# A change to a kernel

A Trainium2 kernel in Tile for eight cores. Each change is traced through the code before it is run; then its result is given, and at the end why.

## The inputs

From the reference program:

~~~python
D_MODEL = 1024
BATCH = 1
SEQ = 512
DEPTH = 1
PLE_DIM = 256
ROPE_THETA = 500000.0
EPS = 1e-6
NEG_INF = -1e30
MIX_WIDTH = D_MODEL
MLA_V_DIM = 64
MLA_NOPE_DIM = 64
MLA_ROPE_DIM = 32
MLA_QK_DIM = MLA_NOPE_DIM + MLA_ROPE_DIM
MLA_WIDTH = MIX_WIDTH // 2
MLA_HEADS = MLA_WIDTH // MLA_V_DIM
MLA_Q_RANK = 3 * D_MODEL // 8
MLA_KV_RANK = 4 * MLA_V_DIM
Q_BLOCK = 128
DIL_HEAD_DIM = 64
DIL_WIDTH = MIX_WIDTH - MLA_WIDTH
DIL_HEADS = DIL_WIDTH // DIL_HEAD_DIM
DIL_ROT_DIM = DIL_HEAD_DIM // 4
DIL_PATTERNS = ((128, 1), (512, 4), (2048, 16))
IN_SPLITS = (MLA_Q_RANK, MLA_KV_RANK, MLA_ROPE_DIM, DIL_WIDTH, DIL_WIDTH, DIL_WIDTH)
IN_WIDTH = sum(IN_SPLITS)
PEER_KEYS = 128
PEER_EXPERTS = PEER_KEYS * PEER_KEYS
PEER_HEADS = 8
PEER_QDIM = 128
PEER_HALF = PEER_QDIM // 2
PEER_TOPK = 16
PEER_CHUNK = 128
kernel_name = "hybrid_mla_dilswa_peer_encoder"
_first_inputs = setup_float32
_narrow_inputs = setup_float32
~~~

The reference program's inputs, by name, type and shape, before any split over the cores:

~~~text
x: bfloat16 [1, 512, 1024]
p: bfloat16 [1, 1, 512, 256]
g_mix: bfloat16 [1, 1024]
w_in: bfloat16 [1, 1024, 2208]
g_cq: bfloat16 [1, 384]
w_uq: bfloat16 [1, 384, 768]
g_ckv: bfloat16 [1, 256]
w_ukv: bfloat16 [1, 256, 1024]
g_out_mla: bfloat16 [1, 512]
g_out_dil: bfloat16 [1, 512]
w_out: bfloat16 [1, 1024, 1024]
g_ffn: bfloat16 [1, 1024]
w_peer_q: bfloat16 [1, 1024, 1024]
peer_keys1: bfloat16 [1, 128, 64]
peer_keys2: bfloat16 [1, 128, 64]
peer_u: bfloat16 [1, 16384, 1024]
peer_v: bfloat16 [1, 16384, 1024]
g_ple: bfloat16 [1, 1024]
w_ple_gate: bfloat16 [1, 1024, 1024]
w_ple_proj: bfloat16 [1, 256, 1024]
g_final: bfloat16 [1024]
~~~

## The kernel

This version passes the check below. Parts that the changes do not touch are left out, as marked.

~~~python
import numpy as np
import ml_dtypes
import concourse.bass as bass
from concourse import mybir
BF = mybir.dt.bfloat16
HF = mybir.dt.float16
F32 = mybir.dt.float32
I32 = mybir.dt.int32
ACT = mybir.ActivationFunctionType
ALU = mybir.AluOpType
AX = mybir.AxisListType
EPS = 1e-6
ALL = ("core_a", "core_b", "hbm")
GROUPS = [list(range(8))]
NEG = -30000.0
def input_shard_spec():
    return {
# ... lines 18 to 20 left out
        "w_peer_q": (None, None, ALL),
# ... lines 22 to 25 left out
def _mult(d):
    d = np.abs(d)
    c = (d <= 64).astype(np.float32)
    c += ((d % 4 == 0) & (d <= 256)).astype(np.float32)
    c += (d % 16 == 0).astype(np.float32)
    return c
def _rope_t(seq, rot):
    inv = 500000.0 ** (-np.arange(0, rot, 2, dtype=np.float32) / rot)
    ang = (np.arange(seq, dtype=np.float32)[:, None] * inv[None, :].astype(np.float32)).T
    c, s = np.cos(ang), np.sin(ang)
    return np.concatenate([c, c], 0), np.concatenate([-s, s], 0)
def kernel(tc, ins, outs):
    nc = tc.nc
    out = outs[0]
    bf = ml_dtypes.bfloat16
    pidx = np.arange(128)
    def pack(parts):
        cols, offs, o = [], {}, 0
        for nm, a in parts:
            a = np.ascontiguousarray(a).view(np.uint16).reshape(128, -1)
            cols.append(a)
            offs[nm] = (o, o + a.shape[1])
            o += a.shape[1]
        return np.concatenate(cols, 1).view(bf), offs, o
    pm = np.zeros((128, 96), np.float16)
    pd = np.zeros((128, 128), np.float16)
    for j in range(32):
        pm[64 + (j + 16) % 32, 64 + j] = 1
# ... lines 54 to 60 stand in the diff
    cm, sm = _rope_t(512, 32)
    cd, sd = _rope_t(512, 16)
    qs = 96.0 ** -0.5
# ... lines 64 to 72 stand in the diff
    NCAND = code.size
    sel = (pidx[:, None] % 16 == np.arange(16)[None, :]).astype(bf)
    cc_, offc, ncol = pack([("code", np.tile(code.astype(np.int32), (128, 1))),
                            ("sel", sel)])
    cc_d = nc.inline_tensor(cc_, name="c_c")
    ropeo = np.stack([np.concatenate([cm[:, 64 * c:64 * c + 64], sm[:, 64 * c:64 * c + 64]], 1) for c in range(8)])
    ropeo_d = nc.inline_tensor(ropeo.astype(np.float32), name="c_ro")
    x, w_in, out_t = ins["x"], ins["w_in"], out
    order = {mybir.EngineType.PE, mybir.EngineType.Activation, mybir.EngineType.DVE}
    with (tc.sbuf_pool(name="cst", bufs=1) as cp, tc.psum_pool(name="psum", bufs=1) as pp,
          tc.manual_schedule(engines=order)):
        nc.scalar.preload_act_table_set("natural_log_exp_and_others")
        SYNC = mybir.DependencyInfo(mybir.DependencyClass.Sync, mybir.DependencyReason.SCHED_ONLY)
        def ps(shape, dt, tag, name):
            return pp.tile(shape, dt, tag=tag, bufs={"mm": 4, "tr": 2, "u": 2}[tag], name=name)
        uT = cp.tile([128, 16, 8, 128], BF, name="uT")
        vsb = cp.tile([128, 16, 1024], BF, name="vsb")
        wq = cp.tile([128, 8, 128], BF, name="wq")
        wpl = cp.tile([128, 8, 1024], BF, name="wpl")
        cat = cp.tile([128, na], BF, name="cat")
        cct = cp.tile([128, ncol], BF, name="cct")
        gmix = cp.tile([128, 8], F32, name="gmix")
        gcol = cp.tile([128, 37], F32, name="gcol")
        hT = cp.tile([128, 8, 64], F32, name="hT")
        xnT = cp.tile([128, 8, 64], HF, name="xnT")
        pproj = cp.tile([128, 8, 64], F32, name="pproj")
        halves = cp.tile([128, 128], BF, name="halves")
        ones = cp.tile([128, 128], BF, name="ones")
        iotaM = cp.tile([128, 128, 16], BF, name="iotaM")
        iotai = cp.tile([128, 128], I32, name="iotai")
        iotar = cp.tile([128, 16, 16], BF, name="iotar")
        epst = cp.tile([128, 4], F32, name="epst")
        one = cp.tile([128, 1], F32, name="one")
        nc.vector.memset(one[:], 1.0)
        EPSC = {1024: 0, 384: 1, 256: 2, 512: 3}
        for n, c in EPSC.items():
            nc.vector.memset(epst[:, c:c + 1], n * EPS)
        def a_(nm, dt=BF):
            o0, o1 = offa[nm]
            return cat[:, o0:o1].bitcast(dt) if dt != BF else cat[:, o0:o1]
        def c_(nm, dt=BF):
            o0, o1 = offc[nm]
            return cct[:, o0:o1].bitcast(dt) if dt != BF else cct[:, o0:o1]
        def stat_r(dst, parts, n, ssp, nm):
            for i, (lh, a) in enumerate(parts):
                nc.tensor.matmul(ssp, lhsT=lh, rhs=a, start=(i == 0), stop=(i == len(parts) - 1))
            nc.scalar.activation(dst, ssp, ACT.Ln, bias=epst[:, EPSC[n]:EPSC[n] + 1])
            nc.scalar.activation(dst, dst, ACT.Exp, scale=-0.5)
        def bc(ap, k):
            return ap.unsqueeze(1).broadcast_to([128, k, ap.shape[-1]])
        def gb(cols, t):
            return cols.unsqueeze(2).broadcast_to([128, cols.shape[-1], t])
        with tc.sbuf_pool(name="front", bufs=1) as fp:
            xo = fp.tile([64, 1024], BF, name="xo")
# ... lines 127 to 132 stand in the diff
                out=wc[:, 2 * q:2 * q + 2, :],
                in_=w_in[0, 256 * q:256 * q + 256, 0:672].rearrange("(k p) c -> p k c", p=128)) for q in range(4)]
            pid = nc.scalar.partition_id()
# ... lines 136 to 144 left out
            bg = []
            def bload(o, i):
                d = nc.sync.dma_start(out=o, in_=i)
                if len(bg) >= 4:
                    tc.add_manual_dep(d.ins, bg[-4].ins.name, SYNC, reason="few loads in flight")
                bg.append(d)
# ... lines 151 to 159 stand in the diff
            nc.gpsimd.memset(dcs[0:64, 0, :], 0.125)
            nc.gpsimd.memset(dcs[64:128, 0, :], 1.0)
# ... lines 162 to 169 stand in the diff
            nc.vector.memset(wur[:, :, 0:64], 0.0)
            wukv = fp.tile([128, 2, 128], BF, name="wukv")
            bload(wukv[:], ins["w_ukv"][0, :, :].rearrange("(k p) c -> p k c", p=128))
            nc.sync.dma_start(out=rms[64:96, :, :].rearrange("p a c -> p (a c)"), in_=rm_d[:, :])
            gload(grow[24:32, 0:64], "g_out_mla", 64)
            gload(grow[24:32, 64:128], "g_out_dil", 64)
            gload(grow[0:8, :], "g_ffn", 128)
# ... lines 177 to 207 stand in the diff
            nc.vector.memset(halves[:], 0.0)
            nc.vector.memset(halves[0:64, 0:64], 1.0)
            nc.vector.memset(halves[64:128, 64:128], 1.0)
            dum = fp.tile([128, 512], BF, name="dum")
            nc.gpsimd.memset(dum[:], 0.0)
            def warm(n):
                w = ps([128, 512], F32, "u", f"warm{len(warmed)}")
                warmed.append(w)
                for _ in range(n):
                    nc.tensor.matmul(w[:], lhsT=ones[:], rhs=dum[:], start=True, stop=True)
            warmed = []
            csend = fp.tile([128, 6, 64], HF, name="csend")
            nc.vector.memset(csend[:, 5, :], 0.0)
            vd = fp.tile([128, 4, 128], HF, name="vd")
            nc.vector.memset(vd[:, :, 0:64], 1.0)
            vm = fp.tile([128, 4, 128], HF, name="vm")
            nc.vector.memset(vm[:, :, 64:128], 1.0)
# ... lines 225 to 230 stand in the diff
            sq = fp.tile([128, 8, 64], BF, tag="sq", bufs=2, name="sq0")
            xraw = fp.tile([128, 8, 64], BF, name="xraw")
            nc.vector.tensor_copy(xraw[:], tp[:])
            nc.vector.tensor_tensor(sq[:], xraw[:], xraw[:], ALU.mult)
            xg = fp.tile([128, 8, 64], F32, tag="xg", bufs=2, name="xg0")
            nc.vector.tensor_tensor(xg[:], xraw[:], gb(gmix[:], 64), ALU.mult)
            r0 = fp.tile([128, 64], F32, name="r0")
            ssp = ps([128, 64], F32, "u", "ss0")
            stat_r(r0[:], [(ones[:], sq[:, k, :]) for k in range(8)], 1024, ssp[:], "0")
            xoT = fp.tile([128, 8, 64], HF, name="xoT")
            xodone = nc.vector.tensor_tensor(xoT[:], xg[:], bc(r0[:], 8), ALU.mult)
            for d in wcl[2:]:
                tc.add_manual_dep(d.ins, xodone.ins.name, SYNC, reason="behind the broadcast of x")
            X0 = cp.tile([128, 8, 8, 64], HF, name="X0", tag="XT")
            with tc.collective(replica_groups=GROUPS, shared_outs=[X0[:]], sems=1, stream="x") as cc:
                inc = cc.remote_dma_broadcast_einops(
                    X0[:], xoT[:], remote_sem=cc.sems[0], repeat="R p k f -> S p k R f")
                cc.wait_inc(cc.sems[0], inc, acquire=[X0[:]])
            warm(10)
            nc.gpsimd.iota(iotaM[:], pattern=[[1, 128], [0, 16]], base=0, channel_multiplier=0,
                           allow_small_or_imprecise_dtypes=True)
# ... lines 252 to 262 stand in the diff
            def head(masked, nm):
                hd = Head()
                hd.masked, hd.nm = masked, nm
                hd.PT = fp.tile([128, 4, 4, 128], HF, name="PT" + nm)
                hd.P, hd.d = {}, {}
                return hd
            def score(hd, i):
                S = ps([128, 512], F32, "mm", f"S{hd.nm}{i}")
                nc.tensor.matmul(S[:], lhsT=hd.q[:, 128 * i:128 * i + 128], rhs=hd.k[:, :], start=True,
                                 stop=not hd.masked)
# ... lines 273 to 278 stand in the diff
                if hd.masked:
                    nc.scalar.activation(P[:], S[:], ACT.Exp, bias=m[:])
                else:
                    d = fp.tile([128, 1], F32, tag="d", name=f"d{hd.nm}{i}", bufs=4)
                    nc.scalar.activation(P[:], S[:], ACT.Exp, bias=m[:], accum_out=d[:])
                    hd.d[i] = d
                hd.P[i] = P
            def scale(hd, i):
                d, P = hd.d[i], hd.P[i]
                nc.vector.reciprocal(d[:], d[:])
                nc.vector.tensor_scalar(P[:], P[:], d[:], None, ALU.mult)
            def turn(hd, i):
                pt = ps([128, 4, 128], HF, "tr", f"pt{hd.nm}{i}")
                for kt in range(4):
                    nc.tensor.transpose(pt[:, 3 - kt, :], hd.P[i][:, 128 * kt:128 * kt + 128], identh)
                if hd.masked:
                    nc.vector.tensor_tensor(
                        hd.PT[:, :, i, :], pt[:],
                        t1[:, 128 * i:128 * i + 512].rearrange("p (a b) -> p a b", a=4), ALU.mult)
# ... lines 298 to 304 stand in the diff
                                     start=(kt == 0), stop=(kt == 3))
            def denom(hd, osl, dsl):
                hd.rec = fp.tile([128, 512], F32, name="rec" + hd.nm, tag="r" + hd.nm)
                nc.scalar.activation(hd.rec[osl, :], hd.O[dsl, :], ACT.Ln)
                nc.scalar.activation(hd.rec[osl, :], hd.rec[osl, :], ACT.Exp, scale=-1.0)
            def settle(hd, osl):
                nc.vector.tensor_tensor(osend[osl, :], hd.O[osl, :], hd.rec[osl, :], ALU.mult)
# ... lines 312 to 318 stand in the diff
                    nc.vector.tensor_scalar(uT[:, e, :, :].bitcast(I32), tpu[:].bitcast(I32), 0, None, ALU.bitwise_or)
            D, M = head(True, "d"), head(False, "m")
            D.v, M.v = vd, vm
            qkp = ps([128, 512], F32, "mm", "qkp")
# ... lines 323 to 325 left out
            qks = fp.tile([128, 512], HF, name="qks")
            nc.scalar.copy(qks[:], qkp[:])
            vps = ps([128, 4, 64], F32, "mm", "vdps")
            def vproj(i):
                for k in range(8):
                    nc.tensor.matmul(vps[:, i, :], lhsT=X0[:, k, 2 * i:2 * i + 2, :].rearrange("p a b -> p (a b)"),
                                     rhs=wd[:, k, 128:192], start=(k == 0), stop=(k == 7))
            vproj(0)
            qkr = ps([128, 512], F32, "mm", "qkr")
            nc.tensor.matmul(qkr[:], lhsT=a_("pd", HF), rhs=qks[:], start=True, stop=True)
            ra = fp.tile([128, 512], HF, tag="ra", name="ra_d")
            rb = fp.tile([128, 512], HF, tag="rb", name="rb_d")
            nc.vector.tensor_tensor(ra[:], qks[:], dcs[:, 0, :], ALU.mult)
            nc.vector.tensor_tensor(rb[:], qkr[:], dcs[:, 1, :], ALU.mult)
            D.q = fp.tile([64, 512], HF, name="qdT")
# ... lines 341 to 349 stand in the diff
                    if c < 5:
                        nc.tensor.matmul(ct[:, c, :], lhsT=wc[:, k, 128 * c:128 * c + 128], rhs=xoT[:, k, :],
                                         start=(k == 0), stop=(k == 7))
# ... lines 353 to 355 left out
            def mla_qk():
                qmp = ps([96, 512], F32, "mm", "qmp")
                qmr = ps([96, 512], F32, "mm", "qmr")
                for w, o in ((wuq, qmp), (wur, qmr)):
                    for k in range(3):
                        nc.tensor.matmul(o[:], lhsT=w[:, k, :], rhs=C[:, k, :, :].rearrange("p a b -> p (a b)"),
                                         start=(k == 0), stop=(k == 2))
                M.q = fp.tile([96, 512], HF, name="qmT")
# ... lines 364 to 370 stand in the diff
                for k in range(2):
                    nc.tensor.matmul(kps[:], lhsT=wukv[:, k, 0:64],
                                     rhs=C[:, 3 + k, :, :].rearrange("p a b -> p (a b)"), start=(k == 0), stop=(k == 1))
                nc.vector.tensor_copy(M.k[64:96, :].rearrange("p (a b) -> p a b", a=8), C[64:96, 5, :, :])
                nc.scalar.copy(M.k[0:64, :], kps[:])
                nc.vector.tensor_tensor(M.q[64:96, :], ram[64:96, :], rbm[64:96, :], ALU.add)
            def mla_v():
                vpm = ps([128, 4, 64], F32, "mm", "vmps")
# ... lines 379 to 383 left out
                nc.scalar.copy(vm[:, :, 0:64], vpm[:])
            sqc = fp.tile([128, 5, 64], BF, name="sqc")
            nc.scalar.activation(sqc[:], ct[:, 0:5, :], ACT.Square)
# ... lines 387 to 450 stand in the diff
                    orecv[:], osend[:].rearrange("p (s f) -> p s f", s=8), remote_sem=cc.sems[0],
                    rearrange="R p S f -> S p R f")
                cc.wait_inc(cc.sems[0], inc, acquire=[orecv[:]])
            gps2 = ps([128, 32], BF, "u", "gpsb")
# ... lines 455 to 466 stand in the diff
            nc.vector.tensor_tensor(og[:], orecv[:], gb(gcol[:, G_OUT:G_OUT + 8], 64), ALU.mult)
            ro = fp.tile([128, 64], F32, name="ro")
            sso = ps([128, 64], F32, "tr", "sso")
            stat_r(ro[:], [(halves[:], sqo[:, k, :]) for k in range(8)], 512, sso[:], "o")
            mx = fp.tile([128, 8, 64], HF, name="mx")
            nc.vector.tensor_tensor(mx[:], og[:], bc(ro[:], 8), ALU.mult)
            sqh = fp.tile([128, 8, 64], BF, tag="sq", bufs=2, name="sqh")
            hg = fp.tile([128, 8, 64], F32, tag="xg", bufs=2, name="hg")
            ssh = ps([128, 64], F32, "tr", "ssh")
            for n in range(2):
                ch = slice(4 * n, 4 * n + 4)
                hp = ps([128, 4, 64], F32, "mm", f"hp{n}")
# ... lines 479 to 483 left out
                nc.vector.tensor_tensor(hT[:, ch, :], hp[:], xraw[:, ch, :], ALU.add)
                nc.scalar.activation(sqh[:, ch, :], hT[:, ch, :], ACT.Square)
                nc.vector.tensor_tensor(hg[:, ch, :], hT[:, ch, :], gb(gcol[:, G_FFN + 4 * n:G_FFN + 4 * n + 4], 64),
# ... lines 487 to 516 stand in the diff
            def onehot(j):
                o1 = qp.tile([128, 128, 16], BF, tag="o1", name=f"o1_{j}", bufs=2)
                o2 = qp.tile([128, 128, 16], BF, tag="o2", name=f"o2_{j}", bufs=2)
                def pb(s):
                    return pix[:, s, 16 * j:16 * j + 16].unsqueeze(1).broadcast_to([128, 128, 16])
                nc.vector.tensor_tensor(o2[:], iotaM[:], pb(1), ALU.is_equal)
                nc.vector.tensor_tensor(o1[:], iotaM[:], pb(0), ALU.is_equal)
                nc.vector.tensor_tensor(o1[:], o1[:], pb(2), ALU.mult)
                oh[j] = (o1, o2)
            def gates(j):
                o1, o2 = oh[j]
                Gs = qp.tile([128, 128, 16], BF, tag="Gs", name=f"Gs{j}", bufs=2)
                for t4 in range(4):
                    gp = ps([128, 4, 128], F32, ("tr", "u")[t4 % 2], f"gp{j}{t4}")
                    for t in range(4):
                        nc.tensor.matmul(gp[:, t, :], lhsT=o2[:, :, 4 * t4 + t], rhs=o1[:, :, 4 * t4 + t],
                                         start=True, stop=True)
                    nc.scalar.copy(Gs[:, :, 4 * t4:4 * t4 + 4].rearrange("p i t -> p t i"), gp[:])
                Gr = qp.tile([128, 8, 16, 16], BF, name=f"Gr{j}")
                with tc.collective(replica_groups=GROUPS, shared_outs=[Gr[:]], sems=1, stream=f"g{j % 2}") as cc:
                    inc = cc.remote_dma_broadcast_einops(
                        Gr[:].rearrange("p r i t -> p r (i t)"), Gs[:].rearrange("p (s i) t -> p s (i t)", s=8),
                        remote_sem=cc.sems[0], rearrange="R p S f -> S p R f")
                    cc.wait_inc(cc.sems[0], inc, acquire=[Gr[:]])
                Grs[j] = Gr
            def weigh(j):
                for e2 in range(2):
                    es = slice(8 * e2, 8 * e2 + 8)
                    nc.vector.tensor_tensor(A[:, es, j, :, :], A[:, es, j, :, :],
                                            Grs[j][:, :, es, :].rearrange("p r e t -> p e r t"), ALU.mult)
            yrs = {}
            ybs = {}
            def second(j, n):
                if n == 0:
                    ybs[j] = qp.tile([128, 1024], BF, tag="yb", name=f"yb{j}", bufs=2)
                yb = ybs[j]
                yp = ps([128, 512], F32, "mm", f"yp{j}{n}")
                for e in range(16):
                    nc.tensor.matmul(yp[:], lhsT=A[:, e, j, :, :].rearrange("p r t -> p (r t)"),
                                     rhs=vsb[:, e, 512 * n:512 * n + 512], start=(e == 0), stop=(e == 15))
                nc.scalar.copy(yb[:, 512 * n:512 * n + 256], yp[:, 0:256])
# ... lines 558 to 560 left out
                yr = qp.tile([128, 1024], BF, name=f"yr{j}", tag="yr", bufs=2)
                with tc.collective(replica_groups=GROUPS, shared_outs=[yr[:]], sems=1, stream=f"y{j % 2}") as cc:
                    inc = cc.remote_dma_broadcast_einops(
                        yr[:], yb[:], remote_sem=cc.sems[0], rearrange="R (S a) f -> S (R a) f")
                    cc.wait_inc(cc.sems[0], inc, acquire=[yr[:]])
# ... lines 566 to 569 left out
            def collect(j):
                js = slice(16 * j, 16 * j + 16)
                yr = yrs[j]
                yt = ps([128, 8, 16], F32, "u", f"yt{j}")
                for c in range(8):
                    nc.tensor.matmul(yt[:, c, :], lhsT=yr[:, 128 * c:128 * c + 128], rhs=c_("sel"), start=True, stop=True)
                nc.vector.tensor_tensor(hT[:, :, js], yt[:], hT[:, :, js], ALU.add)
                nc.vector.tensor_tensor(sqy[:, :, js], hT[:, :, js], hT[:, :, js], ALU.mult)
                nc.vector.tensor_tensor(hgy[:, :, js], hT[:, :, js], gb(gcol[:, G_PLE:G_PLE + 8], 16), ALU.mult)
            def finish_(j):
                js = slice(16 * j, 16 * j + 16)
# ... lines 581 to 588 stand in the diff
            nc.tensor.transpose(tpkk[:], kk[:], ident)
# ... lines 590 to 600 stand in the diff
                for bb in range(2):
                    b = 2 * b2 + bb
                    nc.tensor.matmul(sps[:, bb, :], lhsT=qsb[:, 128 * b:128 * b + 128], rhs=kblk[:],
# ... lines 604 to 608 left out
            for e in range(1, 7):
                first(e)
            vv = qp.tile([128, 4, 2, 16], F32, name="vv")
            for b in range(4):
                for s in range(2):
                    src = senc[:, b, 128 * s:128 * s + 128]
                    t2 = qp.tile([128, 128], F32, tag="t2", name=f"t2_{b}{s}", bufs=2)
# ... lines 616 to 623 left out
            idr = qp.tile([128, 8, 16, 16], BF, name="idr", tag="Gs", bufs=2)
            nc.scalar.copy(idr[:].rearrange("p a r k -> p (a r) k"),
# ... lines 626 to 628 left out
            for a, n1, n2 in blocks:
                nc.vector.tensor_tensor(
                    cand[:, :, o:o + n1 * n2].rearrange("p b (r c) -> p b r c", r=n1),
                    vv[:, :, 0, a:a + n1].unsqueeze(3).broadcast_to([128, 4, n1, n2]),
                    vv[:, :, 1, 0:n2].unsqueeze(2).broadcast_to([128, 4, n1, n2]), ALU.add)
# ... lines 634 to 651 left out
            eq = qp.tile([128, 8, 16, 16], BF, name="eq", tag="Gs", bufs=2)
            nc.vector.tensor_tensor(
                eq[:], rkb[:].rearrange("p s (b k) -> p (s b) k", b=4).unsqueeze(2).broadcast_to([128, 8, 16, 16]),
                iotar[:].unsqueeze(1).broadcast_to([128, 8, 16, 16]), ALU.is_equal)
            nc.vector.tensor_tensor(eq[:], eq[:], idr[:], ALU.mult)
            val = qp.tile([128, 3, 64], BF, name="val")
            for w in (8, 4, 2):
                nc.vector.tensor_tensor(eq[:, :, 0:w, :], eq[:, :, 0:w, :], eq[:, :, w:2 * w, :], ALU.add)
            nc.vector.tensor_tensor(val[:, 0:2, :].rearrange("p s (b k) -> p (s b) k", b=4), eq[:, :, 0, :],
                                    eq[:, :, 1, :], ALU.add)
            nc.scalar.activation(ge[:], ge[:], ACT.Exp)
            gs = qp.tile([128, 4], F32, name="gs")
            nc.vector.tensor_reduce(gs[:], ge[:], AX.X, ALU.add)
            nc.vector.reciprocal(gs[:], gs[:])
            nc.vector.tensor_tensor(val[:, 2, :].rearrange("p (b k) -> p b k", b=4), ge[:],
                                    gs[:].unsqueeze(2).broadcast_to([128, 4, 16]), ALU.mult)
            first(7)
            first(8)
            first(9)
            vt = [ps([16, 2 - q, 512], BF, ("tr", "u")[q], f"vt{q}") for q in range(2)]
            for b in range(4):
                for q in range(3):
                    nc.tensor.transpose(vt[q // 2][:, q % 2, 128 * b:128 * b + 128], val[:, q, 16 * b:16 * b + 16], ident)
# ... lines 675 to 678 left out
            pix = qp.tile([128, 3, 64], BF, name="pix")
            with tc.collective(replica_groups=GROUPS, shared_outs=[pix[:]], sems=1, stream="o") as cc:
                inc = cc.remote_dma_broadcast_einops(
# ... lines 682 to 699 stand in the diff
            onehot(1)
            first(13)
            gates(0)
            onehot(2)
# ... lines 704 to 716 stand in the diff
            collect(0)
            second(1, 1)
# ... lines 719 to 733 left out
            for n in range(2):
                gp2 = ps([128, 4, 64], F32, "mm", f"gate{n}")
                gps_.append(gp2)
                for c in range(4):
                    d0 = 128 * (4 * n + c)
                    for k in range(8):
                        nc.tensor.matmul(gp2[:, c, :], lhsT=wpl[:, k, d0:d0 + 128], rhs=hgy[:, k, :],
                                         start=(k == 0), stop=(k == 7))
                if n == 0:
                    finish_(3)
                    nc.scalar.preload_act_table_set("gelu_and_others")
            for n in range(2):
                ch = slice(4 * n, 4 * n + 4)
                nc.vector.tensor_tensor(gt[:, ch, :], gps_[n][:], bc(ry[:], 4), ALU.mult)
                nc.scalar.activation(gt[:, ch, :], gt[:, ch, :], ACT.Tanh, scale=0.5)
# ... lines 749 to 757 left out
            tpo = [ps([64, 512], F32, "mm", f"tpo{n}") for n in range(2)]
# ... lines 759 to 766 left out
            for n in range(2):
                of = qp.tile([64, 512], BF, name=f"of{n}")
# ... lines 769 to 773 left out
                with tc.collective(replica_groups=GROUPS, shared_outs=[ofull], sems=1, stream=f"y{n}") as cc:
                    inc = cc.remote_dma_broadcast_einops(
                        ofull, of[:], remote_sem=cc.sems[0], repeat="R p f -> S p R f")
                    cc.wait_inc(cc.sems[0], inc, acquire=[ofull])
                nc.sync.dma_start(out=out_t[0, :, 512 * n:512 * n + 512].rearrange("(r p) f -> p r f", p=64),
                                  in_=ofull)
~~~

## The check

Each version is built for the chip and then run in the instruction-level simulator with its race detector on. The run must end, and the outputs must be finite and agree with the reference within bounds. A version can fail by a data race, a semaphore race, a deadlock, NaN or inf, wrong values, a read of memory that it has not written, or a refusal by the build. The simulator fills memory that was never written with NaN and refuses most reads of bytes that still belong to an earlier tile. Tile gives a tile its slot at its first write; tiles of one tag take their slots in the order in which the code first writes them, while other ready work may be reordered; a deadlock over slots is found when the kernel is built.

## Change 1, to the kernel above

~~~diff
--- before.py
+++ after.py
@@ -54,7 +54,7 @@
     for b0 in (0, 64):
         for j in range(16):
             pd[b0 + (j + 8) % 16, b0 + j] = 1
-    ca, offa, na = pack([("identh", np.eye(128, dtype=np.float16)), ("ident", np.eye(128, dtype=bf)), ("pd", pd)])
+    ca, offa, na = pack([("identh", np.eye(128, dtype=np.float16)), ("ident", np.eye(128, dtype=bf)), ("pd", pd), ("pm", pm)])
     ca_d = nc.inline_tensor(ca, name="c_a")
     dd = np.arange(7)
     tb = _mult(128 * (dd[None, :, None] - 3) + pidx[None, None, :] - pidx[:, None, None])
@@ -64,9 +64,10 @@
     rm_d = nc.inline_tensor(np.concatenate([cm * qs, sm * qs], 1).astype(np.float16), name="c_rm")
     rd = np.concatenate([cd, sd], 1)
     rd_d = nc.inline_tensor(np.stack([rd * 0.125, rd]).astype(np.float16), name="c_rd")
-    cb, offb, nb = pack([
-        ("pm", pm), ("t1", tb.astype(bf))])
-    cb_d = nc.inline_tensor(cb, name="c_b")
+    tb = tb.reshape(128, 896)
+    nb = 896
+    cb_d = nc.inline_tensor(tb.astype(bf), name="c_b")
+    cn_d = nc.inline_tensor(np.where(tb == 0, NEG, 0.0).astype(bf), name="c_n")
     blocks = [(0, 1, 16), (1, 1, 8), (2, 2, 5), (4, 4, 3), (8, 8, 1)]
     code = np.concatenate(
         [((a + np.arange(n1))[:, None] * 16 + np.arange(n2)[None, :]).ravel() for a, n1, n2 in blocks])
@@ -127,6 +128,9 @@
             nc.sync.dma_start(out=xo[:], in_=x[0, :, :])
             growa = fp.tile([8, 128], BF, name="growa")
             nc.scalar.dma_start(out=growa[:], in_=ins["g_mix"][0, :].rearrange("(k p) -> k p", p=128))
+            growc = fp.tile([5, 128], BF, name="growc")
+            for o0, o1, nm in ((0, 3, "g_cq"), (3, 5, "g_ckv")):
+                nc.scalar.dma_start(out=growc[o0:o1, :], in_=ins[nm][0, :].rearrange("(k p) -> k p", p=128))
             nc.sync.dma_start(out=cat[:], in_=ca_d[:, :])
             wc = fp.tile([128, 8, 672], BF, name="wc")
             wcl = [nc.sync.dma_start(
@@ -151,9 +155,6 @@
             def gload(o, nm, p):
                 nc.sync.dma_start(out=o, in_=(ins[nm][0, :] if nm != "g_final" else ins[nm][:]).rearrange(
                     "(k p) -> k p", p=p))
-            growc = fp.tile([5, 128], BF, name="growc")
-            gload(growc[0:3, :], "g_cq", 128)
-            gload(growc[3:5, :], "g_ckv", 128)
             cbt = fp.tile([128, nb], BF, name="cbt")
             dcs = fp.tile([128, 2, 512], HF, name="dcs")
             rms = fp.tile([96, 2, 512], HF, name="rms")
@@ -162,8 +163,10 @@
             nc.gpsimd.memset(dcs[:, 1, :], 0.0)
             nc.sync.dma_start(out=dcs[0:16, :, :].rearrange("p a c -> p (a c)"), in_=rd_d[0, :, :])
             nc.sync.dma_start(out=dcs[64:80, :, :].rearrange("p a c -> p (a c)"), in_=rd_d[1, :, :])
+            tbneg = fp.tile([128, nb], BF, name="tbneg")
+            bload(tbneg[:], cn_d[:, :])
+            wcl.append(bg[-1])
             bload(cbt[:], cb_d[:, :])
-            wcl.append(bg[-1])
             wuq = fp.tile([128, 3, 96], BF, name="wuq")
             bload(wuq[:], ins["w_uq"][0, :, :].rearrange("(k p) c -> p k c", p=128))
             wur = fp.tile([128, 3, 96], BF, name="wur")
@@ -177,31 +180,32 @@
             gload(grow[8:16, :], "g_ple", 128)
             gload(grow[16:24, :], "g_final", 128)
             wout = fp.tile([128, 8, 1024], BF, name="wout")
-            uns = []
             pu, pv = ins["peer_u"], ins["peer_v"]
             def load_u(e):
-                un = cp.tile([128, 1024], BF, tag="un", bufs=6, name=f"un{e}")
-                bload(un[:], pu[0, 128 * e:128 * e + 128, :])
-                uns.append(un)
+                bload(vsb[:, e, :], pu[0, 128 * e:128 * e + 128, :])
             for e in range(6):
                 load_u(e)
-            wol = []
+            after_c = len(bg)
+            for e in range(6, 12):
+                load_u(e)
             for hf in range(2):
                 for r4 in range(2):
                     b0 = 512 * hf + 256 * r4
-                    wol.append(len(bg))
                     bload(wout[64 * hf:64 * hf + 64, 4 * r4:4 * r4 + 4, :],
                           ins["w_out"][0, b0:b0 + 256, :].rearrange("(r p) f -> p r f", p=64))
+            after_o = len(bg)
+            for e in range(12, 16):
+                load_u(e)
             kk = cp.tile([128, 128], BF, name="kk")
             bload(kk[:, 0:64], ins["peer_keys1"][0, :, :])
             bload(kk[:, 64:128], ins["peer_keys2"][0, :, :])
+            bload(wq[:], ins["w_peer_q"][0, :, :].rearrange("(k p) c -> p k c", p=128))
+            po = cp.tile([64, 256], BF, name="po")
+            bload(po[:], ins["p"][0, 0, :, :])
+            wpr = cp.tile([128, 2, 1024], BF, name="wpr")
+            bload(wpr[:], ins["w_ple_proj"][0, :, :].rearrange("(k p) c -> p k c", p=128))
             bload(cct[:], cc_d[:, :])
-            bload(wq[:], ins["w_peer_q"][0, :, :].rearrange("(k p) c -> p k c", p=128))
-            for e in range(6, 16):
-                load_u(e)
-            def b_(nm, dt=BF):
-                o0, o1 = offb[nm]
-                return cbt[:, o0:o1].bitcast(dt) if dt != BF else cbt[:, o0:o1]
+            bg_o = len(bg)
             identh, ident = a_("identh", HF), a_("ident")
             identf = cp.tile([128, 128], F32, name="identf")
             nc.vector.memset(ones[:], 1.0)
@@ -225,6 +229,8 @@
             gps = ps([128, 8], BF, "u", "gpsa")
             nc.tensor.transpose(gps[:], growa[:], ident[0:8, 0:8])
             nc.vector.tensor_scalar(gmix[:], gps[:], 32.0, None, ALU.mult)
+            gpc = ps([128, 37], BF, "u", "gpsc")
+            nc.tensor.transpose(gpc[:, 0:5], growc[:], ident[0:5, 0:5])
             tp = ps([128, 8, 64], BF, "tr", "tp_xo")
             for k in range(8):
                 nc.tensor.transpose(tp[:, k, :], xo[:, 128 * k:128 * k + 128], ident[0:64, 0:64])
@@ -252,11 +258,11 @@
             nc.gpsimd.iota(iotai[:], pattern=[[1, 128]], base=0, channel_multiplier=0)
             nc.gpsimd.iota(iotar[:], pattern=[[1, 16], [0, 16]], base=0, channel_multiplier=0,
                            allow_small_or_imprecise_dtypes=True)
-            t1 = b_("t1")
+            t1 = cbt[:]
+            for o0, o1, n in ((24, 27, 384), (27, 29, 256)):
+                nc.vector.tensor_scalar(gcol[:, o0:o1], gpc[:, o0 - 24:o1 - 24], float(n) ** 0.5, None, ALU.mult)
             nc.vector.tensor_copy(wur[:, :, 64:80], wuq[:, :, 80:96])
             nc.vector.tensor_copy(wur[:, :, 80:96], wuq[:, :, 64:80])
-            tbneg = fp.tile([128, 896], BF, name="tbneg")
-            nc.vector.tensor_scalar(tbneg[:], t1, 0.0, NEG, ALU.is_equal, ALU.mult)
             osend = fp.tile([128, 512], HF, name="osend")
             class Head:
                 pass
@@ -273,6 +279,8 @@
                 if hd.masked:
                     nc.tensor.matmul(S[:], lhsT=ident, rhs=tbneg[:, 128 * (3 - i):128 * (3 - i) + 512],
                                      start=False, stop=True)
+                exps(hd, i, S)
+            def exps(hd, i, S):
                 m = fp.tile([128, 1], F32, tag="m", name=f"m{hd.nm}{i}", bufs=4)
                 nc.vector.tensor_reduce(m[:], S[:], AX.X, ALU.max, negate=True)
                 P = fp.tile([128, 512], HF, tag="P", name=f"P{hd.nm}{i}", bufs=4)
@@ -298,7 +306,7 @@
                 else:
                     nc.scalar.copy(hd.PT[:, :, i, :], pt[:])
             def gather(hd):
-                hd.O = ps([128, 512], F32, "mm", "O" + hd.nm)
+                hd.O = ps([128, 512], F32, "u", "O" + hd.nm)
                 for kt in range(4):
                     nc.tensor.matmul(hd.O[:], lhsT=hd.v[:, kt, :],
                                      rhs=hd.PT[:, 3 - kt, :, :].rearrange("p a b -> p (a b)"),
@@ -312,7 +320,7 @@
             def turn_u(e, act=False):
                 tpu = ps([128, 8, 128], BF, "u", f"tpu{e}")
                 for k in range(8):
-                    nc.tensor.transpose(tpu[:, k, :], uns[e][:, 128 * k:128 * k + 128], ident)
+                    nc.tensor.transpose(tpu[:, k, :], vsb[:, e, 128 * k:128 * k + 128], ident)
                 if act:
                     nc.scalar.copy(uT[:, e, :, :], tpu[:])
                 else:
@@ -341,9 +349,6 @@
             D.k = fp.tile([64, 512], HF, name="kdT")
             nc.vector.tensor_tensor(D.k[:], ra[64:128, :], rb[64:128, :], ALU.add)
             nc.vector.tensor_tensor(D.q[:], ra[0:64, :], rb[0:64, :], ALU.add)
-            for i in range(1, 4):
-                vproj(i)
-            nc.scalar.copy(vd[:, :, 64:128], vps[:])
             ct = ps([128, 6, 64], F32, "mm", "ct")
             for c in (5, 0, 1, 2, 3, 4):
                 for k in range(8):
@@ -364,7 +369,7 @@
                 M.k = fp.tile([96, 512], HF, name="kmT")
                 nc.scalar.mul(M.q[0:64, :], qmp[0:64, :], 96.0 ** -0.5)
                 ram = fp.tile([128, 512], F32, name="ra_m", tag="rm")
-                rbm = fp.tile([128, 512], F32, name="rb_m", tag="rd")
+                rbm = fp.tile([128, 512], F32, name="rb_m", tag="rmb")
                 nc.vector.tensor_tensor(ram[64:96, :], qmp[64:96, :], rms[64:96, 0, :], ALU.mult)
                 nc.vector.tensor_tensor(rbm[64:96, :], qmr[64:96, :], rms[64:96, 1, :], ALU.mult)
                 kps = ps([64, 512], F32, "mm", "kps")
@@ -387,64 +392,69 @@
             krs = fp.tile([96, 64], HF, name="krs")
             nc.scalar.copy(krs[64:96, :], ct[64:96, 5, :])
             lo, hi = slice(0, 64), slice(64, 128)
-            score(D, 0)
-            gpc = ps([128, 37], BF, "u", "gpsc")
-            nc.tensor.transpose(gpc[:, 0:5], growc[:], ident[0:5, 0:5])
-            for o0, o1, n in ((24, 27, 384), (27, 29, 256)):
-                nc.vector.tensor_scalar(gcol[:, o0:o1], gpc[:, o0 - 24:o1 - 24], float(n) ** 0.5, None, ALU.mult)
             cg = fp.tile([128, 8, 64], F32, tag="xg", bufs=2, name="cg")
             nc.vector.tensor_tensor(cg[:, 0:5, :], ct[:, 0:5, :], gb(gcol[:, G_CQ:G_CQ + 5], 64), ALU.mult)
+            vproj(1)
             rc = fp.tile([128, 2, 64], F32, name="rc")
             ssc = ps([128, 2, 64], F32, "u", "ssc")
-            stat_r(rc[:, 0, :], [(ones[:], sqc[:, k, :]) for k in range(3)], 384, ssc[:, 0, :], "q")
-            stat_r(rc[:, 1, :], [(ones[:], sqc[:, k, :]) for k in range(3, 5)], 256, ssc[:, 1, :], "k")
-            nc.vector.tensor_tensor(csend[:, 0:3, :], cg[:, 0:3, :], bc(rc[:, 0, :], 3), ALU.mult)
-            nc.vector.tensor_tensor(csend[:, 3:5, :], cg[:, 3:5, :], bc(rc[:, 1, :], 2), ALU.mult)
+            for i, ks in ((0, (0, 1, 2)), (1, (3, 4))):
+                for k in ks:
+                    nc.tensor.matmul(ssc[:, i, :], lhsT=ones[:], rhs=sqc[:, k, :], start=(k == ks[0]), stop=(k == ks[-1]))
+            for i, n in ((0, 384), (1, 256)):
+                nc.scalar.activation(rc[:, i, :], ssc[:, i, :], ACT.Ln, bias=epst[:, EPSC[n]:EPSC[n] + 1])
+            nc.scalar.activation(rc[:], rc[:], ACT.Exp, scale=-0.5)
             krp = ps([96, 64], F32, "tr", "krp")
-            pmh = b_("pm", HF)
+            pmh = a_("pm", HF)
             nc.tensor.matmul(krp[:], lhsT=pmh[64:96, :], rhs=krs[64:96, :], start=True, stop=True)
             kra = fp.tile([96, 128], F32, name="kra")
             nc.vector.tensor_tensor(kra[64:96, 0:64], krs[64:96, :], ropeo_t[64:96, 0:64], ALU.mult)
             nc.vector.tensor_tensor(kra[64:96, 64:128], krp[64:96, :], ropeo_t[64:96, 64:128], ALU.mult)
-            csdone = nc.vector.tensor_tensor(csend[64:96, 5, :], kra[64:96, 0:64], kra[64:96, 64:128], ALU.add)
-            for w in wol:
-                tc.add_manual_dep(bg[w].ins, csdone.ins.name, SYNC, reason="behind the broadcast of c")
+            nc.vector.tensor_tensor(csend[64:96, 5, :], kra[64:96, 0:64], kra[64:96, 64:128], ALU.add)
+            nc.vector.tensor_tensor(csend[:, 3:5, :], cg[:, 3:5, :], bc(rc[:, 1, :], 2), ALU.mult)
+            csdone = nc.vector.tensor_tensor(csend[:, 0:3, :], cg[:, 0:3, :], bc(rc[:, 0, :], 3), ALU.mult)
+            for d in bg[after_c:after_o]:
+                tc.add_manual_dep(d.ins, csdone.ins.name, SYNC, reason="behind the broadcast of c")
             C = fp.tile([128, 6, 8, 64], HF, name="C")
             with tc.collective(replica_groups=GROUPS, shared_outs=[C[:]], sems=1, stream="c") as cc:
                 inc = cc.remote_dma_broadcast_einops(
                     C[:], csend[:], remote_sem=cc.sems[0], repeat="R p k f -> S p k R f")
                 cc.wait_inc(cc.sems[0], inc, acquire=[C[:]])
+            score(D, 0)
+            vproj(2)
+            vproj(3)
+            nc.scalar.copy(vd[:, :, 64:128], vps[:])
             score(D, 1)
             score(D, 2)
             turn(D, 0)
             score(D, 3)
-            turn_u(0, True)
             turn(D, 1)
-            turn_u(1, True)
+            turn_u(0)
             turn(D, 2)
+            turn(D, 3)
+            turn_u(1)
+            gather(D)
+            denom(D, hi, lo)
             mla_qk()
-            turn(D, 3)
+            settle(D, hi)
             mla_v()
-            score(M, 0)
-            score(M, 1)
-            score(M, 2)
-            gather(D)
+            turn_u(2, True)
+            for i in range(4):
+                score(M, i)
+            turn_u(3)
             scale(M, 0)
             turn(M, 0)
-            score(M, 3)
             scale(M, 1)
             turn(M, 1)
-            turn_u(2)
             scale(M, 2)
             turn(M, 2)
             scale(M, 3)
             turn(M, 3)
-            denom(D, hi, lo)
-            turn_u(3)
+            turn_u(4)
             gather(M)
-            settle(D, hi)
             nc.scalar.copy(osend[0:64, 0:256], M.O[0:64, 0:256])
-            nc.vector.tensor_copy(osend[0:64, 256:512], M.O[0:64, 256:512])
+            osdone = nc.vector.tensor_copy(osend[0:64, 256:512], M.O[0:64, 256:512])
+            for d in bg[after_o:bg_o]:
+                tc.add_manual_dep(d.ins, osdone.ins.name, SYNC, reason="behind the exchange of o")
             orecv = fp.tile([128, 8, 64], HF, name="orecv")
             with tc.collective(replica_groups=GROUPS, shared_outs=[orecv[:]], sems=1, stream="o") as cc:
                 inc = cc.remote_dma_broadcast_einops(
@@ -455,12 +465,10 @@
             nc.tensor.transpose(gps2[:], grow[:], ident[0:32, 0:32])
             for o0, o1, p0, n in ((0, 24, 0, 1024), (29, 37, 24, 512)):
                 nc.vector.tensor_scalar(gcol[:, o0:o1], gps2[:, p0:p0 + o1 - o0], float(n) ** 0.5, None, ALU.mult)
-            turn_u(4)
             nc.gpsimd.tensor_copy(identf[:], ident)
-            turn_u(5, True)
+            turn_u(5)
             turn_u(6, True)
             turn_u(7)
-            turn_u(8, True)
             sqo = fp.tile([128, 8, 64], BF, tag="sq", bufs=2, name="sqo")
             nc.vector.tensor_tensor(sqo[:], orecv[:], orecv[:], ALU.mult)
             og = fp.tile([128, 8, 64], F32, tag="xg", bufs=2, name="og")
@@ -487,30 +495,25 @@
                                         ALU.mult)
             rh = fp.tile([128, 64], F32, name="rh")
             stat_r(rh[:], [(ones[:], sqh[:, k, :]) for k in range(8)], 1024, ssh[:], "h")
-            xndone = nc.vector.tensor_tensor(xnT[:], hg[:], bc(rh[:], 8), ALU.mult)
-            first_late = len(bg)
-            po = cp.tile([64, 256], BF, name="po")
-            bload(po[:], ins["p"][0, 0, :, :])
-            wpr = cp.tile([128, 2, 1024], BF, name="wpr")
-            bload(wpr[:], ins["w_ple_proj"][0, :, :].rearrange("(k p) c -> p k c", p=128))
-            for e in range(0, 16, 2):
-                bload(vsb[:, e:e + 2, :], pv[0, 128 * e:128 * e + 256, :].rearrange("(e p) d -> p e d", p=128))
-            for q in range(4):
-                bload(wpl[:, 2 * q:2 * q + 2, :],
-                      ins["w_ple_gate"][0, 256 * q:256 * q + 256, :].rearrange("(k p) c -> p k c", p=128))
-            for d in bg[first_late:]:
-                tc.add_manual_dep(d.ins, xndone.ins.name, SYNC, reason="behind the broadcast of h")
             XT = cp.tile([128, 8, 8, 64], HF, name="XT", tag="XT")
-            with tc.collective(replica_groups=GROUPS, shared_outs=[XT[:]], sems=1, stream="x") as cc:
-                inc = cc.remote_dma_broadcast_einops(
-                    XT[:], xnT[:], remote_sem=cc.sems[0], repeat="R p k f -> S p R k f")
-                cc.wait_inc(cc.sems[0], inc, acquire=[XT[:]])
+            for n in range(2):
+                ks = slice(4 * n, 4 * n + 4)
+                xndone = nc.vector.tensor_tensor(xnT[:, ks, :], hg[:, ks, :], bc(rh[:], 4), ALU.mult)
+                with tc.collective(replica_groups=GROUPS, shared_outs=[XT[:, :, ks, :]], sems=1, stream="xc"[n]) as cc:
+                    inc = cc.remote_dma_broadcast_einops(
+                        XT[:, :, ks, :], xnT[:, ks, :], remote_sem=cc.sems[0], repeat="R p k f -> S p R k f")
+                    cc.wait_inc(cc.sems[0], inc, acquire=[XT[:, :, ks, :]])
         with tc.sbuf_pool(name="peer", bufs=1, reuse_waits="tile") as qp:
             A = qp.tile([128, 16, 4, 8, 16], BF, name="A", tag="A")
-            def first(e):
-                ap = ps([128, 512], F32, "mm", f"ap{e}")
-                for k in range(8):
+            aps = {}
+            def first(e, ks=range(8)):
+                if ks[0] == 0:
+                    aps[e] = ps([128, 512], F32, "mm", f"ap{e}")
+                ap = aps[e]
+                for k in ks:
                     nc.tensor.matmul(ap[:], lhsT=uT[:, e, k, :], rhs=XT[:, :, k, :], start=(k == 0), stop=(k == 7))
+                if ks[-1] < 7:
+                    return
                 nc.scalar.activation(A[:, e, :, :, :].rearrange("p j r t -> p r j t"),
                                      ap[:].rearrange("p (r j t) -> p r j t", r=8, j=4), ACT.Gelu)
             Grs, oh = {}, {}
@@ -581,8 +584,27 @@
                 ssy = ps([128, 16], F32, "u", f"ssy{j}")
                 stat_r(ry[:, js], [(ones[:], sqy[:, k, js]) for k in range(8)], 1024, ssy[:], f"y{j}")
             nc.scalar.preload_act_table_set("gelu_and_others")
-            for e in range(9, 16):
+            tp = ps([128, 2, 64], BF, "tr", "tp_p")
+            for k in range(2):
+                nc.tensor.transpose(tp[:, k, :], po[:, 128 * k:128 * k + 128], ident[0:64, 0:64])
+            pT = cp.tile([128, 2, 64], BF, name="pT")
+            nc.vector.tensor_copy(pT[:], tp[:])
+            for e in range(8, 16):
                 turn_u(e, e % 3 == 1)
+            first_late = len(bg)
+            for e in range(0, 16, 2):
+                bload(vsb[:, e:e + 2, :], pv[0, 128 * e:128 * e + 256, :].rearrange("(e p) d -> p e d", p=128))
+            for q in range(4):
+                bload(wpl[:, 2 * q:2 * q + 2, :],
+                      ins["w_ple_gate"][0, 256 * q:256 * q + 256, :].rearrange("(k p) c -> p k c", p=128))
+            for d in bg[first_late:]:
+                tc.add_manual_dep(d.ins, xndone.ins.name, SYNC, reason="behind the broadcast of h")
+            pj = ps([128, 8, 64], F32, "tr", "pj")
+            for c in range(8):
+                for k in range(2):
+                    nc.tensor.matmul(pj[:, c, :], lhsT=wpr[:, k, 128 * c:128 * c + 128], rhs=pT[:, k, :],
+                                     start=(k == 0), stop=(k == 1))
+            nc.scalar.mul(pproj[:], pj[:], 0.5)
             kblk = qp.tile([128, 256], BF, name="kblk")
             nc.vector.memset(kblk[:], 0.0)
             tpkk = ps([128, 128], BF, "u", "tpkk")
@@ -590,11 +612,14 @@
             nc.vector.tensor_copy(kblk[0:64, 0:128], tpkk[0:64, :])
             nc.vector.tensor_copy(kblk[64:128, 128:256], tpkk[64:128, :])
             qps = ps([128, 512], F32, "mm", "qps")
-            for k in range(8):
-                nc.tensor.matmul(qps[:], lhsT=wq[:, k, :], rhs=XT[:, :, k, :], start=(k == 0), stop=(k == 7))
+            for ks in (range(4), range(4, 8)):
+                for k in ks:
+                    nc.tensor.matmul(qps[:], lhsT=wq[:, k, :], rhs=XT[:, :, k, :], start=(k == 0), stop=(k == 7))
+                if ks[0] == 0:
+                    first(0, ks)
             qsb = qp.tile([128, 512], HF, name="qsb")
             nc.vector.tensor_copy(qsb[:], qps[:])
-            first(0)
+            first(0, range(4, 8))
             senc = qp.tile([128, 4, 256], F32, name="senc")
             for b2 in range(2):
                 sps = ps([128, 2, 256], F32, "tr", f"sps{b2}")
@@ -682,18 +707,7 @@
                     pix[:].rearrange("p s t -> p (s t)"), vsend[:].rearrange("p r s t -> p r (s t)"),
                     remote_sem=cc.sems[0], rearrange="R k S f -> S (R k) f")
                 cc.wait_inc(cc.sems[0], inc, acquire=[pix[:]])
-            tp = ps([128, 2, 64], BF, "u", "tp_p")
-            for k in range(2):
-                nc.tensor.transpose(tp[:, k, :], po[:, 128 * k:128 * k + 128], ident[0:64, 0:64])
-            pT = cp.tile([128, 2, 64], BF, name="pT")
-            nc.scalar.copy(pT[:], tp[:])
             first(10)
-            pj = ps([128, 8, 64], F32, "u", "pj")
-            for c in range(8):
-                for k in range(2):
-                    nc.tensor.matmul(pj[:, c, :], lhsT=wpr[:, k, 128 * c:128 * c + 128], rhs=pT[:, k, :],
-                                     start=(k == 0), stop=(k == 1))
-            nc.scalar.mul(pproj[:], pj[:], 0.5)
             onehot(0)
             first(11)
             first(12)
@@ -704,13 +718,13 @@
             first(14)
             first(15)
             gates(1)
-            nc.scalar.preload_act_table_set("natural_log_exp_and_others")
             weigh(0)
             onehot(3)
             gates(2)
             second(0, 0)
             weigh(1)
             gates(3)
+            nc.scalar.preload_act_table_set("natural_log_exp_and_others")
             second(0, 1)
             weigh(2)
             second(1, 0)
~~~

### Trace

1. Hunks in the diff's order.
   - `pm` moves from the `cb` pack to `ca`, so it is read from `cat`.
   - `tb` becomes a plain [128, 896] constant `cb_d`, and a host-made `cn_d` replaces the on-chip mask.
   - `growc` loads go to the scalar queue, `tbneg` is loaded by DMA, and `wcl` now holds the `tbneg` load.
   - The `un` ring disappears: `peer_u` is staged in `vsb`. `after_c`, `after_o` and `bg_o` mark two gated load groups.
   - `gpsc` (tag "u") is written before `tp_xo`, and gcol 24:29 is written after `warm(10)`.
   - `exps` is split out of `score`, `O` moves from "mm" to "u", and `rb_m` gets tag "rmb".
   - `vproj(1..3)` are spread out, the statistics of c are rewritten, and the heads are reordered.
   - `xnT`/`XT` go out in two halves on streams "x" and "c".
   - `first` takes `ks`. The `vsb`/`wpl` loads and `pT`/`pj` move, and the natural-log preload moves after `gates(3)`.

2. Constants. `_mult` takes (1,7,1)+(1,1,128)-(128,1,1), which gives (128,7,128), so `tb.reshape(128, 896)` keeps the packed order. `t1 = cbt[:]` is 896 wide; the last slice, i=3, is 384:896. For `tbneg`, i=0 reads 384:896 and i=3 reads 0:512. The values are -30000 or 0 in bf16, as the removed vector line made. `pm` is 96 fp16 columns; `a_("pm", HF)[64:96, :]` is [32, 96] against `krs[64:96]`, giving [96, 64]. `b_` has no remaining use in the printed lines.

3. Is gcol 24:29 written before `cg` reads it? `growc` rows 0:3 and 3:5 are loaded on the scalar queue, the transpose with `ident[0:5, 0:5]` fills `gpc[:, 0:5]`, and the vector writes stand ahead of `cg` on the same engine. `ident` comes from `cat`, loaded ahead of the weights. The bf16 transpose has an odd count of five. By the Trainium skill's PSUM page the last slot is paired with zero, which lands in column 5, and no printed line reads column 5.

4. Could early `gpsc` block tag "u" (two slots)? `gpsa` takes one and `gpsc` the other. `ss0` takes the slot of `gpsa` after the `gmix` read. `warm` takes whichever is released: `ss0` is read by the scalar Ln before it, and `gpsc` is read by a vector line that needs nothing from `warm`. No wait runs both ways.

5. Tag "mm", four slots: qkp, vdps, qkr, ct. SD0 needs qkp's slot, freed by the `qks` copy. SD1 needs qkr's or vdps's; the `vd` copy precedes `score(D, 1)`. ct is read by `sqc`, `krs` and `cg` earlier. SD3 finds the fourth. Then qmp, qmr, kps, vmps replace SD0..SD3, whose `exps` stand earlier, and SM0..SM3 replace those. `P` has four buffers; PM0 replaces PD0 after `turn(D, 0)`, and PM3 replaces PD3 after `turn(D, 3)`, both earlier in PE order.

6. Tag "u" from `ssc`: tpu0, tpu1, OD, tpu2, tpu3, tpu4, OM, gpsb, tpu5. OD is read by `denom` and by `settle(D, hi)`, which stands before `turn_u(2, True)`. tpu2 takes tpu1's slot and tpu3 can take OD's. OM is read by the two `osend` copies before gpsb and tpu5 need both slots. Closed by the order of readers.

7. `rec` for D has tag "rd", which `rb_m` formerly shared; with "rmb" separate, no pairing remains. This adds 2 KiB to the front pool while `un` frees six times 2 KiB, so no space sum is needed.

8. PSUM bits. `vproj(1)`, `vproj(2)` and `vproj(3)` each finish k=0..7 before another starts, so a clear by start strikes only finished columns, whose data stay. The two groups in `ssc` likewise run one after the other. `qps` k 0..3, ap0 k 0..3, `qps` 4..7, ap0 4..7 leave two groups open, but in two tiles and therefore two banks. `start=(k == 0)` occurs once in each. The `ks[-1] < 7` return withholds Gelu until the second call, and `aps[e]` keeps the tile.

9. Can gated loads close a cycle? Entries `after_c:after_o` (u6..u11, wout) wait for `csdone`. Work ahead of it uses wc, wd, cat, the gains and other loads, not these. `after_o:bg_o` (u12..15, kk, wq, po, wpr, cct) wait for `osdone`; ahead of it come `turn_u(0..4)` with u0..u4 in the ungated first six, and wuq and wukv loaded before those. `turn_u(5)` and later follow `osdone`. The four-behind chain of `bload` points only backward. `tbneg` waits for `xodone`, which needs neither mask nor later loads; cbt and wuq are first read after it.

10. `vsb` holds `peer_u` and later `peer_v`: can a new load overrun an old read? `turn_u` runs 0, 1, 2, 3, 4, 5, 6, 7, then `range(8, 16)`: all sixteen. The `pv` loads are written after the last. Pair 0 overwrites blocks 0 and 1, read by PE transposes traced earlier on the same tile; pair 14 overwrites 14 and 15, read by the last two. The write-after-read waits come from tracking of the tile. `second` reads `vsb` after these writes. The xndone gate is additional.

11. Split `XT`. It shares the one-slot tag with X0, so a peer's write could meet a late X0 read. X0 readers are qkp and `vproj`; their results feed D, then `osend`. A peer writes either half only after its `hp`, hence after `orecv`, which needs every core's `osend`. That chain orders both halves, even on different streams. The halves are k 0:4 and 4:8, with disjoint bytes; matmuls with k<4 read what the first `acquire` covers. Stream "c" was last used for C, whose wait is consumed before M and hence before `osend`. `xndone` is the second half's write, later than the old gate and still before all dependants.

12. Statistics of c: Ln for i=0 with the 384 bias, i=1 with the 256 bias, one Exp over both. csend 0:3 uses rc 0, 3:5 uses rc 1, and block 5 is zeroed and then filled on 64:96. The collective reads all four vector writes.

13. Remaining moves. tp_p and pj on "tr" have their readers before sps0; po and wpr are in the `osdone` group. `pproj` is a scaled copy, and the Trainium skill's ScalarE page says cheap functions sit in every set. The natural-log preload now follows `first(15)` and the gates copies and still precedes `collect(0)`; lines 719 to 733 are left out, but `finish_(3)` is later.

14. Weighing: no fault was followed to an end. The riskiest accesses are `peer_v` over staged `peer_u` in `vsb`, closed by the `pv` loads standing after `for e in range(8, 16)`, and the second `XT` half on stream "c", closed by the o exchange. What remains uncertain is how the builder treats two collectives on parts of one tile. The version is expected to pass.

Verdict before the run: it passes the check (chance of passing: 82 in 100).

### Result

The version passed the check.

## Why change 1 passed

A near version deadlocked:

~~~text
concourse.bass_interp.DeadlockException: Deadlock detected!
Tile rb_m_504 (needed by I-506, InstTensorTensor from kernel.py::374) is waiting for a slot of tag 'rd' of pool 'front' (bufs=1); all of that tag's slots are held by recd_489.
If the tiles on a line above must be live at the same time, raise bufs= for their tag or give some of them another tag.
Core 0, ins I-191, InstDMACopy from kernel.py::151 deadlocked waiting for instruction I-620, InstTensorCopy from kernel.py::455 to complete in instruction I-191
Core 0, ins I-192, InstDMACopy from kernel.py::151 deadlocked waiting for instruction I-620, InstTensorCopy from kernel.py::455 to complete in instruction I-192
[cut]
~~~

From that version to this one:

~~~diff
--- before.py
+++ after.py
@@ -370,5 +370,5 @@
                 nc.scalar.mul(M.q[0:64, :], qmp[0:64, :], 96.0 ** -0.5)
                 ram = fp.tile([128, 512], F32, name="ra_m", tag="rm")
-                rbm = fp.tile([128, 512], F32, name="rb_m", tag="rd")
+                rbm = fp.tile([128, 512], F32, name="rb_m", tag="rmb")
                 nc.vector.tensor_tensor(ram[64:96, :], qmp[64:96, :], rms[64:96, 0, :], ALU.mult)
                 nc.vector.tensor_tensor(rbm[64:96, :], qmr[64:96, :], rms[64:96, 1, :], ALU.mult)
@@ -504,12 +504,4 @@
                         XT[:, :, ks, :], xnT[:, ks, :], remote_sem=cc.sems[0], repeat="R p k f -> S p R k f")
                     cc.wait_inc(cc.sems[0], inc, acquire=[XT[:, :, ks, :]])
-            first_late = len(bg)
-            for e in range(0, 16, 2):
-                bload(vsb[:, e:e + 2, :], pv[0, 128 * e:128 * e + 256, :].rearrange("(e p) d -> p e d", p=128))
-            for q in range(4):
-                bload(wpl[:, 2 * q:2 * q + 2, :],
-                      ins["w_ple_gate"][0, 256 * q:256 * q + 256, :].rearrange("(k p) c -> p k c", p=128))
-            for d in bg[first_late:]:
-                tc.add_manual_dep(d.ins, xndone.ins.name, SYNC, reason="behind the broadcast of h")
         with tc.sbuf_pool(name="peer", bufs=1, reuse_waits="tile") as qp:
             A = qp.tile([128, 16, 4, 8, 16], BF, name="A", tag="A")
@@ -600,4 +592,12 @@
             for e in range(8, 16):
                 turn_u(e, e % 3 == 1)
+            first_late = len(bg)
+            for e in range(0, 16, 2):
+                bload(vsb[:, e:e + 2, :], pv[0, 128 * e:128 * e + 256, :].rearrange("(e p) d -> p e d", p=128))
+            for q in range(4):
+                bload(wpl[:, 2 * q:2 * q + 2, :],
+                      ins["w_ple_gate"][0, 256 * q:256 * q + 256, :].rearrange("(k p) c -> p k c", p=128))
+            for d in bg[first_late:]:
+                tc.add_manual_dep(d.ins, xndone.ins.name, SYNC, reason="behind the broadcast of h")
             pj = ps([128, 8, 64], F32, "tr", "pj")
             for c in range(8):
~~~

The easiest place to break is the new order `denom(D, hi, lo)`, `mla_qk()`, `settle(D, hi)`. `denom` writes the tile "rec" + "d" under `tag="r" + hd.nm`, that is "rd", and `settle` on the vector engine is its last reader. Between them `mla_qk` writes `rbm`, also on the vector engine, which `tc.manual_schedule(engines=order)` keeps in code order. With `tag="rmb"` the two tiles have separate slots, so `rbm` waits for nothing behind it.

The near version had `tag="rd"` there, and its message names the cycle: I-506 wants a slot of 'rd' (bufs=1) held by recd_489. That slot is released only after `settle`, which stands behind I-506. The rule, one live tile per slot until its last reader, comes from the message and the tag code. I-191 and I-192, waiting for I-620 (likely `osdone`), are consequences: `osdone` needs the M head, which needs `rbm`. Before the change `denom` stood after `mla_qk`, so sharing was harmless.

The near version also wrote the `pv` loads into `vsb` ahead of `for e in range(8, 16)`, so those transposes would have read `peer_v`: likely wrong values, not run alone. Here the loads follow that loop.

On a chip. No chip run of this version is shown, and a pass in the simulator leaves that open.

The trace in hindsight. The forecast was right. Step 7 touched the deciding place: it saw that "rd" had been shared and that "rmb" ends this. It did not work out that sharing would now be a cycle, with `settle` behind the `rbm` write on the vector engine, and step 14 ranked other accesses as riskiest. Step 10 closed the other place where the near version differs. Step 13 rested partly on the left-out lines 719 to 733, and said so. The pass settles, for the build and simulator, the doubt in step 14 about two collectives on parts of one tile.

To carry over. When calls are reordered on an engine held to code order, list tiles that share a one-slot tag and check that the earlier tile's last reader stands before the later tile's first write. When a buffer is reused for staging, check that every read of the first data stands before the overwriting load.
